# A change to a kernel

A Trainium2 kernel in raw Bass. Each change is traced through the code before it is run; then its result is given, and at the end why.

## The inputs

From the reference program:

~~~python
D_MODEL = 1024
BATCH = 1
SEQ = 256
DEPTH = 2
DEC_BATCH = 8
DEC_SEQ = 1
PAST_LEN = 2048
PAGE_SIZE = 128
N_HEADS = 16
HEAD_DIM = 64
WINDOWS = (128, 512, 2048)
DILATIONS = (1, 4, 16)
N_DGROUPS = 3
BAND = 128
N_BUCKETS = 32
MAX_DISTANCE = 2048
POOL_WINDOWS = (2, 4, 8, 16)
POOL_CH = D_MODEL // 4
POOL_STATE = max(POOL_WINDOWS) - 1
N_EGROUPS = 4
EXPERTS_PER_GROUP = 4
N_EXPERTS = N_EGROUPS * EXPERTS_PER_GROUP
TOP_K = 2
D_EXPERT = D_MODEL // 2
MOE_BLOCK = 1024
N_ATT = (DEPTH + 1) // 2
N_POOL = DEPTH // 2
RMS_EPS = 1e-6
NEG = -1e30
kernel_name = 'hybrid_dilated_pool_hmoe_step'
_drawn_inputs = setup_inputs
def setup_inputs(seed: int = 0) -> dict:
    key = jax.random.key(seed)
    ks = jax.random.split(key, 24)
    def nrm(k, shape, s=1.0):
        return s * jax.random.normal(k, shape, jnp.float32)
    def gain(k, shape):
        return 1.0 + 0.02 * jax.random.normal(k, shape, jnp.float32)
    qkv_cols = N_DGROUPS * 3 * N_HEADS * HEAD_DIM
    hd = N_HEADS * HEAD_DIM
    return {
        'x_prompt': nrm(ks[0], (BATCH, SEQ, D_MODEL)),
        'x_sample': nrm(ks[1], (DEC_BATCH, DEC_SEQ, D_MODEL)),
        'cache_kv_w128': nrm(ks[2], (N_ATT, DEC_BATCH, min(WINDOWS[0], PAST_LEN), 2, N_HEADS, HEAD_DIM)),
        'cache_kv_w512': nrm(ks[3], (N_ATT, DEC_BATCH, min(WINDOWS[1], PAST_LEN), 2, N_HEADS, HEAD_DIM)),
        'cache_kv_w2048': nrm(ks[4], (N_ATT, DEC_BATCH, min(WINDOWS[2], PAST_LEN), 2, N_HEADS, HEAD_DIM)),
        'state_pool': nrm(ks[5], (N_POOL, DEC_BATCH, POOL_STATE, D_MODEL)),
        'w_qkv': nrm(ks[6], (N_ATT, D_MODEL, qkv_cols), D_MODEL ** -0.5),
        'q_norm': gain(ks[7], (N_ATT, N_DGROUPS, HEAD_DIM)),
        'k_norm': gain(ks[8], (N_ATT, N_DGROUPS, HEAD_DIM)),
        'w_o': nrm(ks[9], (N_ATT, hd, D_MODEL), hd ** -0.5),
        'rel_bias': nrm(ks[10], (N_BUCKETS, N_DGROUPS * N_HEADS), 0.1),
        'attn_norm': gain(ks[11], (N_ATT, D_MODEL)),
        'pool_norm': gain(ks[12], (N_POOL, D_MODEL)),
        'pool_w': nrm(ks[13], (N_POOL, len(POOL_WINDOWS), POOL_CH, POOL_CH), POOL_CH ** -0.5),
        'pool_b': nrm(ks[14], (N_POOL, D_MODEL), 0.01),
        'pool_scale': gain(ks[15], (N_POOL, D_MODEL)),
        'ffn_norm': gain(ks[16], (DEPTH, D_MODEL)),
        'router_group_w': nrm(ks[17], (DEPTH, D_MODEL, N_EGROUPS), D_MODEL ** -0.5),
        'router_group_b': nrm(ks[18], (DEPTH, N_EGROUPS), 0.01),
        'router_expert_w': nrm(ks[19], (DEPTH, D_MODEL, N_EXPERTS), D_MODEL ** -0.5),
        'router_expert_b': nrm(ks[20], (DEPTH, N_EXPERTS), 0.01),
        'w_gate': nrm(ks[21], (DEPTH, N_EXPERTS, D_MODEL, D_EXPERT), D_MODEL ** -0.5),
        'w_up': nrm(ks[22], (DEPTH, N_EXPERTS, D_MODEL, D_EXPERT), D_MODEL ** -0.5),
        'w_down': nrm(ks[23], (DEPTH, N_EXPERTS, D_EXPERT, D_MODEL), D_EXPERT ** -0.5),
    }
def setup_inputs(seed=0):
    import zlib
    import numpy as np
    out = dict(_drawn_inputs(seed))
    spreads = {}
    factors = {'q_norm': 3.537,
     'k_norm': 3.595,
     'attn_norm': 2.818,
     'pool_b': 4.857,
     'pool_scale': 11.793,
     'router_expert_b': 19.989,
     'pool_norm': 2.909,
     'ffn_norm': 5.045,
     'router_group_b': 8.0}
    for name, (base, spread) in spreads.items():
        noise = np.random.default_rng([zlib.crc32(name.encode()), seed]).standard_normal(out[name].shape)
        drawn = base * np.exp(spread * noise) if base else spread * noise
        out[name] = __import__('jax').numpy.asarray(drawn.astype(out[name].dtype))
    for name, factor in factors.items():
        out[name] = (out[name] * factor).astype(out[name].dtype)
    return out
~~~

## The kernel

This version passes the check below. Parts that the changes do not touch are left out, as marked.

~~~python
from contextlib import ExitStack
import concourse.bass as bass
from concourse import mybir
ALU = mybir.AluOpType
ACT = mybir.ActivationFunctionType
F32 = mybir.dt.float32
I32 = mybir.dt.int32
AX_X = mybir.AxisListType.X
ds = bass.ds
P = 128
DILATIONS = (1, 4, 16)
WINDOWS = (128, 512, 2048)
POOL_WINDOWS = (2, 4, 8, 16)
NEG = -1e30
RMS_EPS = 1e-6
class Chain:
    def __init__(self, eng, sem):
        self.eng, self.sem, self.base, self.k, self.i, self.per = eng, sem, 0, 0, 0, 0
    def __call__(self, instruction):
        instruction.then_inc(self.sem, 1)
        self.k += 1
        self.eng.wait_ge(self.sem, self.i * self.per + (self.base + self.k))
    def enter(self, i, per, first=0):
        self.base += self.k - first * per
        self.k, self.i, self.per = 0, i, per
    def leave(self, end):
        assert self.k == self.per, (self.k, self.per)
        self.base += end * self.per
        self.k, self.i, self.per = 0, 0, 0
def build(nc, x_prompt, x_sample, cache_w128, cache_w512, cache_w2048, state_pool, w_qkv, q_norm,
# ... lines 31 to 34 left out
    _, SEQ, D = x_prompt.shape
    NS = x_sample.shape[0]
    T = SEQ + NS
    KT = D // P
    G = len(WINDOWS)
    NB, GH = rel_bias.shape
    H = GH // G
    HD = D // H
    PAIRS = H // 2
    BH = NS * H
    NE = w_gate.shape[1]
    FT = w_gate.shape[3] // P
    NG = router_group_w.shape[2]
    EPG = NE // NG
    NR = NG + NE
    LAYERS = w_gate.shape[0]
    STATE = state_pool.shape[2]
    BV = 3 * P
    CW = 512
    SLOT = KT * CW
    TPC = CW // P
    NZ = 3 * KT
    NQK = 2 * KT
    CHUNKS = G * NZ // TPC
    caches = (cache_w128, cache_w512, cache_w2048)
    kv_p, kv_s = (kv128_p, kv512_p, kv2048_p), (kv128_s, kv512_s, kv2048_s)
    HALF = NS // 2
    CAP = 64
    NP = NE // 2
    MAX_ROUNDS = LAYERS * NP * -(-T // CAP)
    assert SEQ == 2 * P and BH == P and KT * P == D and LAYERS == 2 and NZ // TPC == 6
    qkvs_dram = nc.dram_tensor("qkv_of_samples", [NS, 3, G, D], F32, kind="Internal").ap()
    bias_dram = nc.dram_tensor("bias_by_distance", [H, G, BV], F32, kind="Internal").ap()
    with ExitStack() as ctx:
        def sb(name, shape):
            return ctx.enter_context(nc.sbuf_tensor(name, shape, F32))
        def sem(name):
            return ctx.enter_context(nc.semaphore(name))
        ring_lo = sb("ring_lo", [P, 4 * SLOT])
        hT = sb("hT", [P, KT, T])
# ... lines 75 to 78 left out
        ident = sb("ident", [P, P])
        ones = sb("ones", [P, P])
        blockones = sb("blockones", [P, P])
        epsc = sb("epsc", [P, 1])
        NVEC = 6 * KT + 2 * G
# ... lines 84 to 94 left out
        small = sb("small", [P, 64])
        tri = sb("tri", [P, P])
        slot_no = sb("slot_no", [P, CAP])
        rounds_f = sb("rounds_f", [P, LAYERS, NP + 1])
        rounds_i = ctx.enter_context(nc.sbuf_tensor("rounds_i", [1, LAYERS * (NP + 1)], I32))
        same_head = sb("same_head", [BH, H])
        def slot(s):
            if s < 4:
                return ring_lo[:, s * SLOT:(s + 1) * SLOT]
            return region_a[:, (s - 4) * SLOT:(s - 3) * SLOT]
        qk = region_a[:, 0:G * 2 * KT * T].rearrange("p (g w k t) -> p g w k t", g=G, w=2, k=KT)
        v_tok = region_a[:, G * 2 * KT * T:].rearrange("p (b g c) -> p b g c", b=2, g=G)
        def cut(start, shape, region=scratch):
            n = 1
            for s in shape:
                n *= s
            assert start + n <= region.shape[1], (start, n)
            names = "abcd"[:len(shape)]
            v = region[:, start:start + n]
            if len(shape) > 1:
                v = v.rearrange(f"p ({' '.join(names)}) -> p {' '.join(names)}",
                                **{c: s for c, s in zip(names, shape)})
            return v
# ... lines 118 to 147 left out
        y_pair = cut(5120, (D,))
        pick = cut(6144, (3, P))
        pick_gate = cut(6528, (3, P))
        place = cut(6912, (T,))
# ... lines 152 to 154 left out
        gates = cut(8080, (3, NE))
        position = cut(8128, (3, NE))
        pair_at = cut(8176, (2, 3, 2))
# ... lines 158 to 161 left out
        PAD = POOL_WINDOWS[-1]
        A0 = 2 * SLOT
        pw = cut(A0, (KT, D // 4), region_a)
        inv_count = cut(A0 + 2048, (4, SEQ), region_a)
        state = cut(A0 + 3072, (D,), region_a)
        state_sum = cut(A0 + 4096, (4, NS), region_a)
        ext = cut(A0 + 4128, (2, 2, PAD + SEQ), region_a)
        pool_z = cut(A0 + 5216, (KT, T), region_a)
        pool_tok = cut(A0 + 7328, (D,), region_a)
        ybuf = cut(A0 + 8352, (2, T), region_a)
        zs_tmp = cut(A0 + 8880, (2, NS), region_a)
        bank = [ctx.enter_context(nc.psum_tensor(f"bank{n}", [P, 512], F32)) for n in range(8)]
        z_bank = [bank[n] for n in (0, 1, 6, 7)]
        x_landed, consts_landed, vecs_landed = sem("x_landed"), sem("consts_landed"), sem("vecs_landed")
        cache_copied = sem("cache_copied")
        ring_full = [sem(f"ring_full{n}") for n in range(6)]
        dve_own, act_own = sem("dve_own"), sem("act_own")
        setup_done, vecs_turned, bias_made = sem("setup_done"), sem("vecs_turned"), sem("bias_made")
        bias_copied, bias_stored = sem("bias_copied"), sem("bias_stored")
        x_turned, h_filled = sem("x_turned"), sem("h_filled")
        squares_ready, sums_ready = sem("squares_ready"), sem("sums_ready")
        root_ready, u_ready = sem("root_ready"), sem("u_ready")
        z_ready, zsq_ready, zsum_ready = sem("z_ready"), sem("zsq_ready"), sem("zsum_ready")
        zroot_ready, zn_ready, zn_kept = sem("zroot_ready"), sem("zn_ready"), sem("zn_kept")
        z_turned, z_stored, tokens_sent = sem("z_turned"), sem("z_stored"), sem("tokens_sent")
        q_rep_landed = [sem(f"q_rep_landed{n}") for n in range(2)]
# ... lines 188 to 202 left out
        rounds_ready, pick_ready, shifted = sem("rounds_ready"), sem("pick_ready"), sem("shifted")
        gathered, slots_dve, slots_act = sem("gathered"), sem("slots_dve"), sem("slots_act")
        place_made, place_ready, y_half, y_copied = sem("place_made"), sem("place_ready"), sem("y_half"), sem("y_copied")
        spread, spread_added, layer_added = sem("spread"), sem("spread_added"), sem("layer_added")
# ... lines 207 to 217 left out
        ATTN_G, POOL_G, FFN_G, POOL_B, POOL_S = 0, KT, (2 * KT, 3 * KT), 4 * KT, 5 * KT
        QK_G = 6 * KT
        N_CONSTS = 11 + 2 * LAYERS
        SENT_PER_G = 4
        RING_KV = CHUNKS // 3
        RING_WO = RING_KV + 2
# ... lines 224 to 230 left out
        SLOTS = ((2, 3, 4), (5, 0, 1))
        FIRST_USES = (RING_WO + 1, RING_WO + 1, RING_WO, 0, 0, 0)
        def norm_sums(pe, n):
            pe.wait_ge(squares_ready, n + 1)
            for k in range(KT):
                last = nc.tensor.matmul(bank[7][:, 0:T], ones[:], sq[:, k, :], start=(k == 0), stop=(k == KT - 1))
            last.then_inc(sums_ready, 1)
        def norm_root(act_e, n, h_done, count):
            act_e.wait_ge(h_done, count)
            nc.scalar.activation(sq[:, :, :], hT[:], ACT.Square).then_inc(squares_ready, 1)
            act_e.wait_ge(sums_ready, n + 1)
            nc.scalar.activation(rstd[:, 0, :], bank[7][:, 0:T], ACT.Sqrt, bias=epsc[:, 0:1], scale=1.0 / D).then_inc(root_ready, 1)
        def norm_apply(dve, chain, n, gain):
            dve.wait_ge(root_ready, n + 1)
            chain(nc.vector.reciprocal(rstd[:, 1, :], rstd[:, 0, :]))
            for k in range(KT):
                last = nc.vector.scalar_tensor_tensor(out=uT[:, k, :], in0=hT[:, k, :], scalar=vecs[:, gain + k:gain + k + 1],
                                                      in1=rstd[:, 1, :], op0=ALU.mult, op1=ALU.mult)
            last.then_inc(u_ready, 1)
        def all_rounds(eng, layer, one_round, pair_start=None, chain=None):
            eng.wait_ge(rounds_ready, layer + 1)
            with eng.Fori(0, NP) as p:
                first, end = (eng.value_load(rounds_i[0:1, ds(p + (layer * (NP + 1) + n), 1)], min_val=n, max_val=MAX_ROUNDS)
                              for n in range(2))
                if pair_start is not None:
                    chain.enter(p, 2)
                    pair_start(layer, p)
                with eng.Fori(first, end) as q:
                    one_round(q, p)
            if chain is not None:
                chain.leave(NP)
        @block.sync
        def _(sp):
            sp.dma_start(x_tok[:, 0:2, :], x_prompt[0].rearrange("(b p) c -> p b c", p=P)).then_inc(x_landed, 16)
            sp.dma_start(x_tok[0:NS, 2, :], x_sample[:, 0, :]).then_inc(x_landed, 16)
            PIECES = (1, 4, 16)
# ... lines 267 to 271 left out
            def move(g, b, n):
                views = []
                for v in moved[g]:
                    v = v[b] if isinstance(b, int) else v[ds(b, 1)].rearrange("a n x y -> (a n) x y")
                    views.append(v[n] if isinstance(n, int) else v[ds(n, 1)].rearrange("a x y -> (a x) y"))
                sp.dma_start(views[0], views[1]).then_inc(cache_copied, 16)
            N_PIECES = NS * sum(PIECES)
            IN_QKV = 10
# ... lines 280 to 291 left out
            def bias_load(h, b):
                sp.dma_start(bias_t[:, b], bass.AP(tensor=bias_dram.tensor, offset=h * (G * BV),
                                                   ap=[[1, P], [BV, G], [1, SEQ]])).then_inc(bias_landed[b], 16)
# ... lines 295 to 315 left out
            def expert(e, odd, what):
                s = SLOTS[odd][what]
                src = expert_w[what]
                src = src[e] if isinstance(e, int) else src[ds(e, 1)].rearrange("a p k f -> p (a k) f")
                sp.dma_start(slot(s).rearrange("p (k f) -> p k f", k=FT if what == 2 else KT), src).then_inc(ring_full[s], 16)
# ... lines 321 to 356 left out
            def rounds_at(layer, p):
                return sp.value_load(rounds_i[0:1, ds(p + layer * (NP + 1), 1)], min_val=1, max_val=MAX_ROUNDS)
# ... lines 359 to 377 left out
        @block.gpsimd
        def _(pool):
            pool.dma_start(pool_s[0, :, 0:STATE - 1, :].rearrange("b s c -> b (s c)"),
                           state_pool[0, :, 1:STATE, :].rearrange("b s c -> b (s c)")).then_inc(tokens_sent, 16)
            for g in range(G):
                def load_k(b):
                    pool.dma_start(slot(3)[:, b % 4 * D:(b % 4 + 1) * D], k_strided[g][b]).then_inc(k_landed[b % 4], 16)
                def load_q(b):
                    pool.dma_start(q_rep[b % 2][:, :], qkvs_dram[b, 0, ds(g, 1), :].to_broadcast([P, D])).then_inc(q_rep_landed[b % 2], 16)
                for b in range(4):
                    load_k(b)
                for n in range(NQK):
                    pool.wait_ge(zn_ready, g * NZ + n + 1)
                    nc.gpsimd.tensor_copy(qk[:, g, n // KT, n % KT, :], zn[:, n % 4, :]).then_inc(zn_kept, 1)
                    if n == KT + 3:
                        pool.wait_ge(z_stored, g * NZ + KT)
                        pool.dma_start(qkvs_dram[:, 0, g], qkv_s[0:NS, 0, :]).then_inc(q_sent, 16)
                    if n == KT + 5:
                        pool.wait_ge(q_sent, g * 16 + 16)
                        for b in range(2):
                            load_q(b)
                for b in range(NS):
                    pool.wait_ge(scored, g * NS + b + 1)
                    if b + 2 < NS:
                        load_q(b + 2)
                    if b + 4 < NS:
                        load_k(b + 4)
                pool.wait_ge(z_stored, (g + 1) * NZ)
                pool.dma_start(qkvs_dram[:, 1:3, g], qkv_s[0:NS, 1:3, :]).then_inc(rows_sent, 16)
                dst = kv_p[g][0, 0].rearrange("t w h e -> t w (h e)")
                if g == 0:
                    pool.dma_start(dst[:, 0, :], k_tok[1]).then_inc(tokens_sent, 16)
                    for a in range(2):
                        pool.dma_start(dst[a * HD:(a + 1) * HD, 1, :], v_tok[a * HD:(a + 1) * HD, 1, g, :]).then_inc(tokens_sent, 16)
                else:
                    for b in range(2):
                        pool.dma_start(dst[b * P:(b + 1) * P, 0, :], k_tok[b]).then_inc(tokens_sent, 16)
                    pool.dma_start(dst[:, 1, :].rearrange("(b p) c -> p b c", p=P), v_tok[:, :, g, :]).then_inc(tokens_sent, 16)
                pool.wait_ge(rows_sent, g * 16 + 16)
                pool.dma_start(kv_s[g][0, :, kv_s[g].shape[2] - 1].rearrange("b w h e -> b w (h e)"),
                               qkv_s[0:NS, 1:3, :]).then_inc(tokens_sent, 16)
            def stage_qk(pair, u):
                one = ds(pair, 1)
                for blk in range(2):
                    nc.gpsimd.tensor_copy(q_st[:, u, :, blk * P:(blk + 1) * P][:, :, ::-1],
                                          qk[:, :, 0, one, blk * P:(blk + 1) * P].rearrange("p g a t -> p (g a) t"))
                nc.gpsimd.tensor_copy(k_st[:, u], qk[:, :, 1, one, 0:SEQ].rearrange("p g a t -> p (g a) t")).then_inc(qk_staged, 1)
            def stage_v(pair, u):
                nc.gpsimd.tensor_copy(v_st[:, u].rearrange("p b (g c) -> p b g c", g=G),
                                      v_tok[:, :, :, ds(pair * P, P)]).then_inc(v_staged, 1)
            pool.wait_ge(tokens_sent, 16 * SENT_PER_G * G + 16)
            for pair in range(2):
                stage_qk(pair, pair)
            pool.wait_ge(sample_done, 1)
            for pair in range(2):
                stage_v(pair, pair)
            with pool.Fori(1, PAIRS // 2) as i:
                for u in range(2):
                    pool.wait_ge(scores_ready, i * 4 + (2 * u - 2))
                    stage_qk(i * 2 + u, u)
                    pool.wait_ge(pv_ready, i * 4 + (2 * u - 2))
                    stage_v(i * 2 + u, u)
        @block.scalar
        def _(ac):
            dma = ac.dma_start
            dma(ident[:], c_ident).then_inc(consts_landed, 16)
            dma(bucket_p[0:NB + 1, :, :], c_bucket_prompt).then_inc(consts_landed, 16)
            dma(bucket_s[:], c_bucket_sample.rearrange("g n k -> n g k")).then_inc(consts_landed, 16)
            dma(tab[0:NB, :], rel_bias).then_inc(consts_landed, 16)
            dma(same_batch[:], c_same_batch).then_inc(consts_landed, 16)
            dma(rank[:], c_rank[:, 0:NE]).then_inc(consts_landed, 16)
            dma(slot_no[:], c_rank[:, NE:NE + CAP]).then_inc(consts_landed, 16)
            dma(same_head[:], c_rank[:, NE + CAP:]).then_inc(consts_landed, 16)
            dma(tri[:], c_tri).then_inc(consts_landed, 16)
            for at, v in ((ATTN_G, attn_norm[0]), (POOL_G, pool_norm[0]), (POOL_B, pool_b[0]), (POOL_S, pool_scale[0])):
                dma(vec_rows[at:at + KT, :], v.rearrange("(k p) -> k p", p=P)).then_inc(vecs_landed, 16)
            dma(vec_rows[FFN_G[0]:FFN_G[0] + 2 * KT, :], ffn_norm.rearrange("l (k p) -> (l k) p", p=P)).then_inc(vecs_landed, 16)
            for w, v in enumerate((q_norm, k_norm)):
# ... lines 456 to 468 left out
            with ac.Fori(0, G) as g:
                for s in range(NZ + 4):
# ... lines 471 to 480 left out
                    if s >= 4:
# ... lines 482 to 491 left out
                        if what == 2:
                            nc.scalar.activation(v_tok[:, :, ds(g, 1), at].rearrange("p b a c -> p (b a) c"),
                                                 src[:, 0:2 * P].rearrange("p (b c) -> p b c", b=2), ACT.Copy)
                        nc.scalar.activation(qkv_s[0:NS, what, at], src[0:NS, 2 * P:3 * P], ACT.Copy).then_inc(z_stored, 1)
            ac.wait_ge(rows_sent, 16 * G)
            ac.wait_ge(q_sent, 16 * G)
# ... lines 498 to 505 left out
            nc.scalar.activation(s_rows[:, :, :], s_rows[:, :, :], ACT.Exp, bias=small[:, 36:37],
                                 accum_out=small[:, 37:38]).then_inc(s_exp_ready, 1)
            def step(i, s, live, behind):
                h = i * 4 + s
                if live:
# ... lines 511 to 514 left out
                    nc.scalar.activation(probs[:, b, G * P:], probs[:, b, G * P:], ACT.Exp,
                                         bias=small[:, 8 * b + 2:8 * b + 3], accum_out=small[:, 8 * b + 4:8 * b + 5]).then_inc(exps_ready, 1)
                if s % 2 == 0 and behind >= 4:
                    pair, u = i * 2 + (s // 2 - 2), s // 2 % 2
# ... lines 519 to 523 left out
                if 1 <= behind <= H:
                    b = (s - 1) % 2
                    ac.wait_ge(pt_ready, h)
                    nc.scalar.activation(probsT[:, b, 4 * P:8 * P], bank[4][:, :], ACT.Copy)
                    nc.scalar.activation(probsT[:, b, 8 * P:], bank[5][:, 0:P], ACT.Copy).then_inc(pt_copied_act, 1)
            for s in range(4):
                step(0, s, True, s)
# ... lines 531 to 542 left out
            for layer in range(LAYERS):
# ... lines 544 to 551 left out
                for b in range(3):
                    n = P if b < 2 else NS
                    ac.wait_ge(u_turned, 6 * layer + 2 * b + 2)
                    nc.scalar.activation(u_tok[0:n, b, D // 2:], bank[2 * b + 1][0:n, :], ACT.Copy).then_inc(u_tok_act, 1)
                for which in range(2):
                    ac.wait_ge(router_arg, 2 * layer + which + 1)
                    v = rt[:, 1, :, 0:NG] if which == 0 else rt[:, 12, :, 0:1]
                    nc.scalar.activation(v, v, ACT.Exp).then_inc(router_exp, 1)
                def one_round(q, p):
                    ac.wait_ge(place_made, q + 1)
                    nc.scalar.activation(place, bank[6][:, 0:T], ACT.Copy).then_inc(place_ready, 1)
                    ac.wait_ge(gathered, q * 2 + 2)
                    nc.scalar.activation(u_slots[:, KT // 2:, :], bank[1].rearrange("p (k n) -> p k n", n=P), ACT.Copy).then_inc(slots_act, 1)
                    for e in range(2):
                        rows = slice(e * CAP, (e + 1) * CAP)
                        ac.wait_ge(up_ready[e], q + 1)
                        nc.scalar.activation(silu[rows], bank[2][rows, :], ACT.Silu).then_inc(silu_ready, 1)
                    for a in range(2):
                        ac.wait_ge(y_half, q * 2 + (a + 1))
                        nc.scalar.activation(y_pair[:, a * 512:(a + 1) * 512], bank[4 + a][:, :], ACT.Copy).then_inc(y_copied, 1)
                all_rounds(ac, layer, one_round)
            ac.wait_ge(pool_sent, 32)
        @block.vector
        def _(dve):
# ... lines 576 to 591 left out
            for k in range(KT):
                dve.wait_ge(x_turned, k + 1)
                vec.tensor_copy(hT[:, k, :], bank[k % 4][:, 0:T]).then_inc(h_filled, 1)
            dve.wait_ge(bias_made, 1)
            for g in range(G):
# ... lines 597 to 602 left out
            with dve.Fori(0, G) as g:
                chain.enter(g, NQK + 1 + NS)
                chain(vec.tensor_copy(gains[:], vecs[:, ds(g * 2 + QK_G, 2)]))
                for n in range(NZ):
# ... lines 607 to 610 left out
                    if n < NQK:
                        dve.wait_ge(zroot_ready, g * NQK + (n + 1))
                        chain(vec.reciprocal(zri[:, n % 2, :], zr[:, n % 2, :]))
                        vec.scalar_tensor_tensor(out=zn[:, n % 4, :], in0=z_bank[n % 4][:, 0:T], scalar=gains[:, n // KT:n // KT + 1],
                                                 in1=zri[:, n % 2, :], op0=ALU.mult, op1=ALU.mult).then_inc(zn_ready, 1)
                    else:
                        dve.wait_ge(z_ready, g * NZ + (n + 1))
                        vec.tensor_copy(zn[:, n % 4, :], z_bank[n % 4][:, 0:T]).then_inc(zn_ready, 1)
                    b = n - (NZ - 2 - NS)
                    if 0 <= b < NS:
# ... lines 621 to 624 left out
                        vec.tensor_reduce(out=s_keys[:, ds(g, 1), b * H:(b + 1) * H].rearrange("p a h -> p (a h)"),
                                          in_=k_tile.rearrange("p (h e) -> p h e", e=HD), axis=AX_X, op=ALU.add).then_inc(scored, 1)
                dve.wait_ge(z_turned, g * NZ + NZ)
                dve.wait_ge(zn_kept, g * NQK + NQK)
# ... lines 629 to 696 left out
            def wide(v, n):
                return v.to_broadcast([P, 3, n])
            def router(layer):
                lg, le = logits[:, :, 0:NG], logits[:, :, NG:]
                r = [rt[:, n] for n in range(16)]
                for b in range(3):
                    n = P if b < 2 else NS
                    dve.wait_ge(u_turned, 6 * layer + 2 * b + 1)
                    vec.tensor_copy(u_tok[0:n, b, 0:D // 2], bank[2 * b][0:n, :]).then_inc(u_tok_dve, 1)
                chain(vec.memset(logits[:, 2, :], 0.0))
                dve.wait_ge(logits_made, layer + 1)
                vec.tensor_copy(logits[:, 0:2, :], bank[6][:, 0:2 * NR].rearrange("p (t n) -> p t n", t=2))
                chain(vec.tensor_copy(logits[0:NS, 2, :], bank[6][0:NS, 2 * NR:3 * NR]))
                gmax = r[0][:, :, 0:1]
                chain(vec.tensor_reduce(out=gmax, in_=lg, axis=AX_X, op=ALU.max))
                vec.tensor_tensor(r[1][:, :, 0:NG], lg, wide(gmax, NG), ALU.subtract).then_inc(router_arg, 1)
                chain(vec.tensor_tensor(r[2][:, :, 0:NG], lg, wide(gmax, NG), ALU.is_equal))
                rk = rank[:, :].rearrange("p (a n) -> p a n", a=1)
                chain(vec.tensor_tensor(r[2][:, :, 0:NG], r[2][:, :, 0:NG], rk[:, :, 0:NG].to_broadcast([P, 3, NG]), ALU.mult))
                chain(vec.tensor_reduce(out=r[3][:, :, 0:1], in_=r[2][:, :, 0:NG], axis=AX_X, op=ALU.max))
                chain(vec.tensor_tensor(r[2][:, :, 0:NG], r[2][:, :, 0:NG], wide(r[3][:, :, 0:1], NG), ALU.is_equal))
                for g in range(NG):
                    last = vec.tensor_copy(r[4][:, :, g * EPG:(g + 1) * EPG], wide(r[2][:, :, g:g + 1], EPG))
                chain(last)
                chain(vec.tensor_tensor(r[5], le, r[4], ALU.mult))
                chain(vec.tensor_scalar(r[4], r[4], -1.0, -NEG, ALU.add, ALU.mult))
                chain(vec.tensor_tensor(r[5], r[5], r[4], ALU.add))
                def first_of_largest(src, top, out):
                    chain(vec.tensor_reduce(out=top, in_=src, axis=AX_X, op=ALU.max))
                    chain(vec.tensor_tensor(out, src, wide(top, NE), ALU.is_equal))
                    chain(vec.tensor_tensor(out, out, rk.to_broadcast([P, 3, NE]), ALU.mult))
                    chain(vec.tensor_reduce(out=r[3][:, :, 0:1], in_=out, axis=AX_X, op=ALU.max))
                    chain(vec.tensor_tensor(out, out, wide(r[3][:, :, 0:1], NE), ALU.is_equal))
                first_of_largest(r[5], r[6][:, :, 0:1], r[7])
                chain(vec.tensor_scalar(r[8], r[7], 2 * NEG, None, ALU.mult))
                chain(vec.tensor_tensor(r[8], r[8], r[5], ALU.add))
                first_of_largest(r[8], r[9][:, :, 0:1], r[10])
                vec.tensor_tensor(r[12][:, :, 0:1], r[9][:, :, 0:1], r[6][:, :, 0:1], ALU.subtract).then_inc(router_arg, 1)
                dve.wait_ge(router_exp, 2 * layer + 2)
                chain(vec.tensor_reduce(out=r[11][:, :, 0:1], in_=r[1][:, :, 0:NG], axis=AX_X, op=ALU.add))
                chain(vec.tensor_scalar(r[13][:, :, 0:1], r[12][:, :, 0:1], 1.0, None, ALU.add))
                chain(vec.tensor_tensor(r[13][:, :, 0:1], r[13][:, :, 0:1], r[11][:, :, 0:1], ALU.mult))
                chain(vec.reciprocal(r[14][:, :, 0:1], r[13][:, :, 0:1]))
                chain(vec.tensor_tensor(r[15][:, :, 0:1], r[14][:, :, 0:1], r[12][:, :, 0:1], ALU.mult))
                vec.tensor_tensor(chosen, r[7], r[10], ALU.add).then_inc(chosen_ready, 1)
                chain(vec.tensor_tensor(r[7], r[7], wide(r[14][:, :, 0:1], NE), ALU.mult))
                chain(vec.tensor_tensor(r[10], r[10], wide(r[15][:, :, 0:1], NE), ALU.mult))
                chain(vec.tensor_tensor(gates, r[7], r[10], ALU.add))
                dve.wait_ge(positions_made, layer + 1)
                chain(vec.memset(position[:, 2, :], 0.0))
                vec.tensor_tensor(position[:, 0:2, :], bank[6][:, 64:64 + 2 * NE].rearrange("p (b e) -> p b e", b=2), chosen[:, 0:2, :], ALU.mult)
                chain(vec.tensor_tensor(position[0:NS, 2, :], bank[6][0:NS, 64 + 2 * NE:64 + 3 * NE], chosen[0:NS, 2, :], ALU.mult))
                chain(vec.tensor_scalar(position, position, -1.0, None, ALU.add))
                chain(vec.tensor_reduce(out=pair_max, in_=bank[6][:, 128:128 + NE].rearrange("p (n a) -> p n a", a=2), axis=AX_X, op=ALU.max))
                chain(vec.tensor_scalar(pair_rounds, pair_max, float(CAP), 1.0, ALU.is_gt, ALU.add))
                for full in range(2 * CAP, T, CAP):
                    chain(vec.scalar_tensor_tensor(out=pair_rounds, in0=pair_max, scalar=float(full), in1=pair_rounds, op0=ALU.is_gt, op1=ALU.add))
                rf = rounds_f[:, layer, :]
                chain(vec.tensor_copy(rf[:, 0:1], rounds_f[:, 0, NP:]) if layer else vec.memset(rf[:, 0:1], 0.0))
                for p in range(NP):
                    chain(vec.tensor_tensor(rf[:, p + 1:p + 2], rf[:, p:p + 1], pair_rounds[:, p:p + 1], ALU.add))
                vec.tensor_copy(rounds_i[0:1, layer * (NP + 1):(layer + 1) * (NP + 1)], rounds_f[0:1, layer, :]).then_inc(rounds_ready, 1)
            def pair_start(layer, p):
                e = p * 2
                chain(vec.tensor_copy(pair_at[:, 0], position[:, :, ds(e, 2)]))
                chain(vec.tensor_copy(pair_at[:, 1], gates[:, :, ds(e, 2)]))
                vec.memset(small[:, 62:63], 0.0)
            def one_round(q, p):
                for b in range(3):
                    n = P if b < 2 else NS
                    for e in range(2):
                        at = slice(e * CAP, (e + 1) * CAP)
                        vec.tensor_scalar(pick_gate[0:n, b, at], slot_no[0:n, :], pair_at[0:n, 0, b, e:e + 1], pair_at[0:n, 1, b, e:e + 1],
                                          ALU.is_equal, ALU.mult)
                        last = vec.tensor_scalar(pick[0:n, b, at], slot_no[0:n, :], pair_at[0:n, 0, b, e:e + 1], None, ALU.is_equal)
                last.then_inc(pick_ready, 1)
                dve.wait_ge(pick_ready, q + 1)
                vec.tensor_scalar(pair_at[:, 0], pair_at[:, 0], -float(CAP), None, ALU.add).then_inc(shifted, 1)
                dve.wait_ge(shifted, q + 1)
                dve.wait_ge(gathered, q * 2 + 1)
                vec.tensor_copy(u_slots[:, 0:KT // 2, :], bank[0].rearrange("p (k n) -> p k n", n=P)).then_inc(slots_dve, 1)
                for e in range(2):
                    rows = slice(e * CAP, (e + 1) * CAP)
                    dve.wait_ge(silu_ready, q * 2 + (e + 1))
                    vec.tensor_tensor(hid_rows[rows], bank[3][rows, :], silu[rows], ALU.mult).then_inc(hid_rows_ready, 1)
                    dve.wait_ge(hid_turned, q * 2 + (e + 1))
                    vec.tensor_copy(hid[:, :, e, :], bank[0][:, e * FT * CAP:(e + 1) * FT * CAP].rearrange("p (f n) -> p f n", f=FT)).then_inc(hid_ready, 1)
                for m in range(KT):
                    dve.wait_ge(spread, q * KT + (m + 1))
                    vec.tensor_tensor(hT[:, m, :], bank[6 + m % 2][:, 0:T], hT[:, m, :], ALU.add).then_inc(spread_added, 1)
            def experts(layer):
                dve.wait_ge(rounds_ready, layer + 1)
                all_rounds(dve, layer, one_round, pair_start, chain)
                vec.memset(small[:, 61:62], 0.0).then_inc(layer_added, 1)
            norm_apply(dve, chain, 1, FFN_G[0])
            router(0)
            experts(0)
            norm_apply(dve, chain, 2, POOL_G)
            dve.wait_ge(u_ready, 3)
            dve.wait_ge(pool_landed, 16 * 7)
            chain(vec.memset(ext[:, :, :, 0:PAD], 0.0))
            for gi, win in enumerate(POOL_WINDOWS):
                u2 = uT[:, 2 * gi:2 * gi + 2, 0:SEQ]
# ... lines 800 to 810 left out
                vec.scalar_tensor_tensor(out=pool_z[:, 2 * gi:2 * gi + 2, SEQ:], in0=zs_tmp, scalar=1.0 / win, in1=us,
                                         op0=ALU.mult, op1=ALU.subtract).then_inc(pooled, 1)
                dve.wait_ge(pooled, gi + 1)
            for a in range(2):
# ... lines 815 to 817 left out
            for m in range(KT):
                dve.wait_ge(pool_y_ready, m + 1)
                chain(vec.tensor_scalar(ybuf[:, m % 2, :], bank[1 + m % 2][:, 0:T], vecs[:, POOL_B + m:POOL_B + m + 1],
                                        vecs[:, POOL_S + m:POOL_S + m + 1], ALU.add, ALU.mult))
                vec.tensor_tensor(hT[:, m, :], hT[:, m, :], ybuf[:, m % 2, :], ALU.add).then_inc(pool_y_added, 1)
            norm_apply(dve, chain, 3, FFN_G[1])
            router(1)
# ... lines 825 to 831 left out
        def _(pe):
# ... lines 833 to 835 left out
            pe.wait_ge(vecs_landed, 16 * (5 + 4 * G))
            nc.tensor.transpose(bank[7][:, 0:NVEC], vec_rows[:], ident[0:NVEC, 0:NVEC]).then_inc(vecs_turned, 1)
            pe.wait_ge(x_landed, 32)
            for k in range(KT):
                if k >= 4:
                    pe.wait_ge(h_filled, k - 3)
                for b in range(2):
                    nc.tensor.transpose(bank[k % 4][:, b * P:(b + 1) * P], x_tok[:, b, k * P:(k + 1) * P], ident[:])
                nc.tensor.transpose(bank[k % 4][:, SEQ:T], x_tok[0:NS, 2, k * P:(k + 1) * P], ident[0:NS, 0:NS]).then_inc(x_turned, 1)
            for g in range(G):
                last = mm(bank[4 + g][0:H, 0:BV], tab[:, g * H:(g + 1) * H], bucket_p[0:NB + 1, g, :], start=True, stop=True)
# ... lines 847 to 964 left out
            def router(layer, n_norm):
                pe.wait_ge(u_ready, n_norm + 1)
                for b in range(3):
                    n = P if b < 2 else NS
                    out = bank[6][0:n, b * NR:(b + 1) * NR]
                    for k in range(KT):
                        mm(out, uT[:, k, b * P:b * P + n], wr[:, layer, k, :], start=(k == 0), stop=False)
                    last = mm(out, ones[0:1, 0:n], brow[:, layer, :], start=False, stop=True)
                last.then_inc(logits_made, 1)
                for b in range(3):
                    n = P if b < 2 else NS
                    for k in range(KT):
                        last = nc.tensor.transpose(bank[2 * b + k // 4][0:n, k % 4 * P:(k % 4 + 1) * P], uT[:, k, b * P:b * P + n], ident[:])
                        if k % 4 == 3:
                            last.then_inc(u_turned, 1)
                pe.wait_ge(chosen_ready, layer + 1)
                sizes = (P, P, NS)
                for b in range(3):
                    out = bank[6][0:sizes[b], 64 + b * NE:64 + (b + 1) * NE]
                    for a in range(b + 1):
                        w = tri if a == b else ones
                        mm(out, w[0:sizes[a], 0:sizes[b]], chosen[0:sizes[a], a, :], start=(a == 0), stop=(a == b))
                for a in range(3):
                    last = mm(bank[6][:, 128:128 + NE], ones[0:sizes[a], :], chosen[0:sizes[a], a, :], start=(a == 0), stop=(a == 2))
                last.then_inc(positions_made, 1)
                pe.wait_ge(u_tok_dve, 3 * layer + 3)
                pe.wait_ge(u_tok_act, 3 * layer + 3)
            weights = [(slot(a).rearrange("p (k f) -> p k f", k=KT), slot(b).rearrange("p (k f) -> p k f", k=KT),
                        slot(c).rearrange("p (k f) -> p k f", k=FT)) for a, b, c in SLOTS]
            def one_round(q, p, layer):
                def weights_there(s):
                    pe.wait_ge(ring_full[s], p * 16 + 16 * (layer * NP + FIRST_USES[s] + 1))
                pe.wait_ge(pick_ready, q + 1)
                sizes = (P, P, NS)
                for m in range(KT):
                    for b in range(3):
                        last = mm(bank[m // 4][:, m % 4 * P:(m % 4 + 1) * P], u_tok[0:sizes[b], b, m * P:(m + 1) * P],
                                  pick[0:sizes[b], b, :], start=(b == 0), stop=(b == 2))
                    if m % 4 == 3:
                        last.then_inc(gathered, 1)
                for b in range(3):
                    last = nc.tensor.transpose(bank[6][:, b * P:b * P + sizes[b]], pick_gate[0:sizes[b], b, :], ident[0:sizes[b], 0:sizes[b]])
                last.then_inc(place_made, 1)
                pe.wait_ge(slots_dve, q + 1)
                pe.wait_ge(slots_act, q + 1)
                def turn_hidden(e):
                    rows = slice(e * CAP, (e + 1) * CAP)
                    pe.wait_ge(hid_rows_ready, q * 2 + (e + 1))
                    for f in range(FT):
                        at = (e * FT + f) * CAP
                        if f == 0:
                            mm(bank[0][:, at:at + CAP], hid_rows[rows, f * P:(f + 1) * P], ident[rows, rows], start=True, stop=True)
                        else:
                            last = nc.tensor.transpose(bank[0][:, at:at + CAP], hid_rows[rows, f * P:(f + 1) * P], ident[rows, rows])
                    last.then_inc(hid_turned, 1)
                def down(e, a):
                    weights_there(SLOTS[e][2])
                    pe.wait_ge(hid_ready, q * 2 + (e + 1))
                    for f in range(FT):
                        last = mm(bank[4 + a][e * CAP:(e + 1) * CAP, :], hid[:, f, e, :], weights[e][2][:, f, a * 512:(a + 1) * 512],
                                  start=(f == 0), stop=(f == FT - 1))
                    return last
                for e in range(2):
                    rows = slice(e * CAP, (e + 1) * CAP)
                    for w in range(2):
                        weights_there(SLOTS[e][w])
                        for k in range(KT):
                            last = mm(bank[2 + w][rows, :], u_slots[:, k, rows], weights[e][w][:, k, :], start=(k == 0), stop=(k == KT - 1))
                        if e == 1 and w == 0:
                            turn_hidden(0)
                    last.then_inc(up_ready[e], 1)
                down(0, 0)
                turn_hidden(1)
                down(0, 1).then_inc(down_even_done, 1)
                down(1, 0).then_inc(y_half, 1)
                down(1, 1).then_inc(y_half, 1)
                pe.wait_ge(place_ready, q + 1)
                for m in range(KT):
                    if m % 4 == 0:
                        pe.wait_ge(y_copied, q * 2 + (m // 4 + 1))
                    if m >= 2:
                        pe.wait_ge(spread_added, q * KT + (m - 1))
                    mm(bank[6 + m % 2][:, 0:T], y_pair[:, m * P:(m + 1) * P], place, start=True, stop=True).then_inc(spread, 1)
            def experts(layer):
                all_rounds(pe, layer, lambda q, p: one_round(q, p, layer))
            norm_sums(pe, 1)
            router(0, 1)
            experts(0)
            norm_sums(pe, 2)
            pe.wait_ge(pool_landed, 16 * 7)
            for k in range(KT):
                last = mm(bank[0][:, k * NS:(k + 1) * NS], state[0:NS * STATE, k * P:(k + 1) * P], state_sum[0:NS * STATE, k // 2, :], start=True, stop=True)
# ... lines 1057 to 1072 left out
            experts(1)
            pe.wait_ge(layer_added, LAYERS)
            for b in range(3):
                n = P if b < 2 else NS
# ... lines 1077 to 1080 left out
def constants():
# ... lines 1082 to 1085 left out
    def bucket(dist):
        df = np.maximum(dist, exact).astype(np.float32)
        large = exact + (np.log(df / np.float32(exact)) / np.float32(math.log(max_distance / exact))
                         * np.float32(n_buckets - exact)).astype(np.int32)
        return np.where(dist < exact, dist, np.minimum(large, n_buckets - 1))
# ... lines 1091 to 1101 left out
    rank = np.tile(np.concatenate([16 - np.arange(16), np.arange(64)]).astype(np.float32), (P, 1))
    rank = np.concatenate([rank, np.tile(np.eye(16, dtype=np.float32), (ns, 1))], 1)
# ... lines 1104 to 1112 left out
_INS = ['x_prompt', 'x_sample', 'cache_kv_w128', 'cache_kv_w512', 'cache_kv_w2048', 'state_pool', 'w_qkv', 'q_norm',
        'k_norm', 'w_o', 'rel_bias', 'attn_norm', 'pool_norm', 'pool_w', 'pool_b', 'pool_scale', 'ffn_norm',
        'router_group_w', 'router_group_b', 'router_expert_w', 'router_expert_b', 'w_gate', 'w_up', 'w_down']
_OUTS = [(1, 256, 1024), (8, 1, 1024), (1, 1, 128, 2, 16, 64), (1, 1, 256, 2, 16, 64), (1, 1, 256, 2, 16, 64),
         (1, 1, 15, 1024), (1, 8, 128, 2, 16, 64), (1, 8, 512, 2, 16, 64), (1, 8, 2048, 2, 16, 64), (1, 8, 15, 1024)]
def kernel(**inputs):
# ... lines 1119 to 1125 left out
    for name, a in given:
        arrays[f"in_{name}_dram"] = a
        args.append(nc.dram_tensor(f"in_{name}_dram", a.shape, _mybir.dt.from_np(a.dtype), kind="ExternalInput").ap())
    for i, shape in enumerate(_OUTS):
        args.append(nc.dram_tensor(f"out_{i}_dram", shape, _mybir.dt.float32, kind="ExternalOutput").ap())
# ... lines 1131 to 1134 left out
~~~

## The check

Each version is built for the chip and then run in the instruction-level simulator with its race detector on. The run must end, and the outputs must be finite and agree with the reference within bounds. A version can fail by a data race, a semaphore race, a deadlock, NaN or inf, wrong values, a read of memory that it has not written, or a refusal by the build. The simulator fills memory that was never written with NaN and refuses most reads of bytes that still belong to an earlier tile.

## Change 1, to the kernel above

~~~diff
--- before.py
+++ after.py
@@ -171,11 +171,12 @@
         ybuf = cut(A0 + 8352, (2, T), region_a)
         zs_tmp = cut(A0 + 8880, (2, NS), region_a)
         bank = [ctx.enter_context(nc.psum_tensor(f"bank{n}", [P, 512], F32)) for n in range(8)]
+        spread_bank = [bank[n] for n in (2, 3, 6, 7)]
         z_bank = [bank[n] for n in (0, 1, 6, 7)]
         x_landed, consts_landed, vecs_landed = sem("x_landed"), sem("consts_landed"), sem("vecs_landed")
         cache_copied = sem("cache_copied")
         ring_full = [sem(f"ring_full{n}") for n in range(6)]
-        dve_own, act_own = sem("dve_own"), sem("act_own")
+        dve_own, pool_own = sem("dve_own"), sem("pool_own")
         setup_done, vecs_turned, bias_made = sem("setup_done"), sem("vecs_turned"), sem("bias_made")
         bias_copied, bias_stored = sem("bias_copied"), sem("bias_stored")
         x_turned, h_filled = sem("x_turned"), sem("h_filled")
@@ -437,6 +438,33 @@
                     stage_qk(i * 2 + u, u)
                     pool.wait_ge(pv_ready, i * 4 + (2 * u - 2))
                     stage_v(i * 2 + u, u)
+            chain = Chain(pool, pool_own)
+            def carry(place):
+                return nc.gpsimd.tensor_tensor(small[:, place:place + 1], epsc[:, 0:1], epsc[:, 0:1], ALU.add)
+            def pair_start(layer, p):
+                e = p * 2
+                chain(nc.gpsimd.tensor_copy(pair_at[:, 0], position[:, :, ds(e, 2)]))
+                chain(nc.gpsimd.tensor_copy(pair_at[:, 1], gates[:, :, ds(e, 2)]))
+                carry(56)
+            def one_round(q, p):
+                pool.wait_ge(place_made, q + 1)
+                carry(57)
+                for b in range(3):
+                    n = P if b < 2 else NS
+                    for e in range(2):
+                        at = slice(e * CAP, (e + 1) * CAP)
+                        nc.gpsimd.tensor_scalar(pick_gate[0:n, b, at], slot_no[0:n, :], pair_at[0:n, 0, b, e:e + 1],
+                                                pair_at[0:n, 1, b, e:e + 1], ALU.is_equal, ALU.mult)
+                        last = nc.gpsimd.tensor_scalar(pick[0:n, b, at], slot_no[0:n, :], pair_at[0:n, 0, b, e:e + 1], None, ALU.is_equal)
+                last.then_inc(pick_ready, 1)
+                pool.wait_ge(pick_ready, q + 1)
+                carry(58)
+                nc.gpsimd.tensor_scalar(pair_at[:, 0], pair_at[:, 0], -float(CAP), None, ALU.add).then_inc(shifted, 1)
+                pool.wait_ge(shifted, q + 1)
+                carry(59)
+            carry(55).then_inc(place_made, 1)
+            for layer in range(LAYERS):
+                all_rounds(pool, layer, one_round, pair_start, chain)
         @block.scalar
         def _(ac):
             dma = ac.dma_start
@@ -558,10 +586,10 @@
                     v = rt[:, 1, :, 0:NG] if which == 0 else rt[:, 12, :, 0:1]
                     nc.scalar.activation(v, v, ACT.Exp).then_inc(router_exp, 1)
                 def one_round(q, p):
-                    ac.wait_ge(place_made, q + 1)
-                    nc.scalar.activation(place, bank[6][:, 0:T], ACT.Copy).then_inc(place_ready, 1)
                     ac.wait_ge(gathered, q * 2 + 2)
                     nc.scalar.activation(u_slots[:, KT // 2:, :], bank[1].rearrange("p (k n) -> p k n", n=P), ACT.Copy).then_inc(slots_act, 1)
+                    ac.wait_ge(place_made, q + 2)
+                    nc.scalar.activation(place, bank[6][:, 0:T], ACT.Copy).then_inc(place_ready, 1)
                     for e in range(2):
                         rows = slice(e * CAP, (e + 1) * CAP)
                         ac.wait_ge(up_ready[e], q + 1)
@@ -756,23 +784,7 @@
                 for p in range(NP):
                     chain(vec.tensor_tensor(rf[:, p + 1:p + 2], rf[:, p:p + 1], pair_rounds[:, p:p + 1], ALU.add))
                 vec.tensor_copy(rounds_i[0:1, layer * (NP + 1):(layer + 1) * (NP + 1)], rounds_f[0:1, layer, :]).then_inc(rounds_ready, 1)
-            def pair_start(layer, p):
-                e = p * 2
-                chain(vec.tensor_copy(pair_at[:, 0], position[:, :, ds(e, 2)]))
-                chain(vec.tensor_copy(pair_at[:, 1], gates[:, :, ds(e, 2)]))
-                vec.memset(small[:, 62:63], 0.0)
             def one_round(q, p):
-                for b in range(3):
-                    n = P if b < 2 else NS
-                    for e in range(2):
-                        at = slice(e * CAP, (e + 1) * CAP)
-                        vec.tensor_scalar(pick_gate[0:n, b, at], slot_no[0:n, :], pair_at[0:n, 0, b, e:e + 1], pair_at[0:n, 1, b, e:e + 1],
-                                          ALU.is_equal, ALU.mult)
-                        last = vec.tensor_scalar(pick[0:n, b, at], slot_no[0:n, :], pair_at[0:n, 0, b, e:e + 1], None, ALU.is_equal)
-                last.then_inc(pick_ready, 1)
-                dve.wait_ge(pick_ready, q + 1)
-                vec.tensor_scalar(pair_at[:, 0], pair_at[:, 0], -float(CAP), None, ALU.add).then_inc(shifted, 1)
-                dve.wait_ge(shifted, q + 1)
                 dve.wait_ge(gathered, q * 2 + 1)
                 vec.tensor_copy(u_slots[:, 0:KT // 2, :], bank[0].rearrange("p (k n) -> p k n", n=P)).then_inc(slots_dve, 1)
                 for e in range(2):
@@ -783,11 +795,11 @@
                     vec.tensor_copy(hid[:, :, e, :], bank[0][:, e * FT * CAP:(e + 1) * FT * CAP].rearrange("p (f n) -> p f n", f=FT)).then_inc(hid_ready, 1)
                 for m in range(KT):
                     dve.wait_ge(spread, q * KT + (m + 1))
-                    vec.tensor_tensor(hT[:, m, :], bank[6 + m % 2][:, 0:T], hT[:, m, :], ALU.add).then_inc(spread_added, 1)
+                    vec.tensor_tensor(hT[:, m, :], spread_bank[m % 4][:, 0:T], hT[:, m, :], ALU.add).then_inc(spread_added, 1)
             def experts(layer):
                 dve.wait_ge(rounds_ready, layer + 1)
-                all_rounds(dve, layer, one_round, pair_start, chain)
-                vec.memset(small[:, 61:62], 0.0).then_inc(layer_added, 1)
+                all_rounds(dve, layer, one_round)
+                vec.memset(small[:, 62:63], 0.0).then_inc(layer_added, 1)
             norm_apply(dve, chain, 1, FFN_G[0])
             router(0)
             experts(0)
@@ -1002,11 +1014,12 @@
                                   pick[0:sizes[b], b, :], start=(b == 0), stop=(b == 2))
                     if m % 4 == 3:
                         last.then_inc(gathered, 1)
-                for b in range(3):
-                    last = nc.tensor.transpose(bank[6][:, b * P:b * P + sizes[b]], pick_gate[0:sizes[b], b, :], ident[0:sizes[b], 0:sizes[b]])
-                last.then_inc(place_made, 1)
                 pe.wait_ge(slots_dve, q + 1)
                 pe.wait_ge(slots_act, q + 1)
+                for b in range(3):
+                    last = mm(bank[6][:, b * P:b * P + sizes[b]], pick_gate[0:sizes[b], b, :], ident[0:sizes[b], 0:sizes[b]],
+                              start=True, stop=True)
+                last.then_inc(place_made, 1)
                 def turn_hidden(e):
                     rows = slice(e * CAP, (e + 1) * CAP)
                     pe.wait_ge(hid_rows_ready, q * 2 + (e + 1))
@@ -1042,9 +1055,9 @@
                 for m in range(KT):
                     if m % 4 == 0:
                         pe.wait_ge(y_copied, q * 2 + (m // 4 + 1))
-                    if m >= 2:
-                        pe.wait_ge(spread_added, q * KT + (m - 1))
-                    mm(bank[6 + m % 2][:, 0:T], y_pair[:, m * P:(m + 1) * P], place, start=True, stop=True).then_inc(spread, 1)
+                    if m >= 4:
+                        pe.wait_ge(spread_added, q * KT + (m - 3))
+                    mm(spread_bank[m % 4][:, 0:T], y_pair[:, m * P:(m + 1) * P], place, start=True, stop=True).then_inc(spread, 1)
             def experts(layer):
                 all_rounds(pe, layer, lambda q, p: one_round(q, p, layer))
             norm_sums(pe, 1)
~~~

### Trace

1. The hunks, in order.
 - Declarations: `spread_bank` = banks 2, 3, 6, 7. Semaphore `act_own` is replaced by `pool_own`.
 - GpSimd block: gains a chain, `carry` (writes `small` 55 to 59, reads `epsc`), `pair_start`, and `one_round` writing `pick`, `pick_gate` and `pair_at`. An extra first increment goes to `place_made`.
 - Scalar: the `place` copy moves behind `slots_act` and waits `place_made >= q + 2`.
 - Vector: loses `pair_start` and the pick block with its waits on `pick_ready` and `shifted`. Its adds read `spread_bank[m % 4]`, and the closing memset moves from column 61 to 62.
 - Tensor: the `pick_gate` turn becomes `mm`, placed after the `slots_dve`/`slots_act` waits. The spread uses four banks with `spread_added >= q*KT + (m - 3)`.

2. Names. `Chain(pool, pool_own)` uses the new semaphore. Any use of `act_own` would sit in left-out lines; none is printed. The old printed kernel declares it only. `carry(place)` shadows `place` inside itself only, harmlessly.

3. Chain arithmetic on GpSimd. `enter(p, 2)` starts at base 0, so the two copies wait for 2p+1 and 2p+2. `leave(8)` finds k = 2 = per and sets base 16. Layer 1 then waits for 16+2p+1 and 16+2p+2. Each pair increments exactly twice, since `carry(56)` has no increment. The Vector chain no longer enters or leaves here; its k simply continues with i = 0, per = 0, and all its calls in the routers are outside loops.

4. Who writes what GpSimd reads?
 - `position` and `gates` come from Vector, chained before `rounds_i`, whose copy raises `rounds_ready`. `all_rounds` waits for `layer + 1` on GpSimd before `value_load`.
 - `slot_no` is a DMA load that Vector read at this same place before. Vector's wait for it precedes `rounds_ready`, so GpSimd inherits it.
 - `epsc` is written in setup, in left-out lines. GpSimd has passed many `zn_ready` waits by then, which follow setup on Vector and Scalar.

5. `place_made` by hand. `carry(55)` makes it 1.
 - q=0: GpSimd waits for 1, builds picks, `pick_ready` = 1. Tensor gathers, waits for slots, does the three products, `place_made` = 2. Scalar waits for 2.
 - q=1: GpSimd waits for 2, Tensor makes 3, Scalar waits for 3.
 - Last q = N-1: GpSimd N, Tensor N+1, Scalar N+1.
 Two engines increment it. Could Tensor's increment stand in for GpSimd's? Tensor's first one needs `pick_ready` 1, which comes after GpSimd's wait on its own increment. They are strictly ordered, and no wait has two possible sources.

6. Are `pick` and `pick_gate` free when GpSimd rewrites them for q+1? `place_made` = q+2 is raised by the last product reading `pick_gate`, issued after all gathers reading `pick`. The Trainium skill's TensorE page says matmuls start and complete in program order. Both reads are over.

7. GpSimd against itself. The GPSIMD page warns that consecutive Pool instructions are no barrier between cores when partitions differ. Every read here is on its own partition, and in addition `pick_ready` is awaited before the shift, `shifted` before the next round or pair, and each copy by the chain. `pair_at[:, 1]` is rewritten only after `pick_ready` of the last round. The `carry` columns repeat only with such waits between. This closes.

8. Legality. The new GpSimd compute operands are all SBUF fp32: `pair_at`, `position`, `gates`, `slot_no`, `pick`, `pick_gate`, `small`, `epsc`. None is PSUM. Pointer scalars share one dtype and the partition range 0:n. The `mm` for b=2 has 8 contraction partitions and 8 columns, writing bank 6 columns 256:264; total 264 fp32 fits 512. It computes `pick_gate.T @ ident`, the same result as the transpose.

9. The removed Vector block used to make `pick_ready` prove that Vector had finished round q-1. What now protects the banks at the gather? Bank 0 was last read by Vector's `hid` copy for e=1, and `down(1, 0)` waits `hid_ready >= 2q+2`. Bank 1 was last read by Scalar under `slots_act`, awaited by Tensor in the same round. In the first round of a layer, `u_tok_dve` and `u_tok_act` at 3*layer+3 cover both banks.

10. Bank 6 at the place products: the last reader is Vector's add of m=6 in round q-1. Had the turn stayed before the slot waits, nothing would cover it. It now follows `slots_dve >= q+1`, raised by a Vector copy issued after all eight adds of q-1; the PSUM page calls the Vector queue strict FIFO, with engine-attached updates firing on completion. First round: Vector's reads of bank 6 in the router precede `rounds_ready`.

11. Banks 2 and 3 are new to the spread. Gate/up of round q+1 write them after `slots_dve` q+2, so after the adds. Spread m=0 (bank 2) follows Scalar's Silu reads: Tensor waited `hid_rows_ready` 2q+2, which follows `silu_ready` 2q+2. Spread m=1 (bank 3) follows Vector's `hid_rows` read under that same count.

12. Spread waits. m=0..3 use banks 2, 3, 6, 7 without `spread_added`. Bank 6 at m=2 needs Scalar's `place` read gone: `place_ready >= q+1`. Bank 7 at m=3 needs m=7 of q-1 added: `slots_dve`. m=4 waits 8q+1 (m=0 added), m=5 8q+2, m=7 8q+4 (m=3 added). Vector reads `spread_bank[m % 4]`, the same index.

13. Vector's own `hT`. Add m in round q+1 follows `spread`, which follows `slots_dve` q+2, which follows add m of round q. `silu` rewritten by Scalar waits `up_ready`, behind the same `slots_dve`. `u_slots` half 0 is rewritten after `gathered` 2q+1, behind Tensor's older reads. `place` is rewritten after `place_made` q+2, behind the previous spreads.

14. Deadlock? Scalar q: `gathered`, `slots_act`, then `place_made`. Tensor: gather, slots, place, gate/up. Neither waits on something the other issues later. GpSimd needs only Tensor's previous round. All engines take the same `rounds_i` bounds, with at least one round per pair.

15. Layer boundary. Vector rewrites `position` and `gates` in layer 1 while GpSimd could still read layer 0? The copies for pair 7 are chained before its picks, then `pick_ready`, Tensor, `spread`, Vector. The final shift writes only `pair_at`, which Vector no longer touches. `layer_added` follows all adds. Banks 1 and 2 in the pool layer lie behind `squares_ready`, which needs the finished `hT`.

16. `small` columns 55 to 59: `carry(55)` runs while attention uses `small` (columns 2 to 15 printed, 36 and 37 in the sample step). Whether a left-out line uses 55 is not visible; printed ones do not.

17. Forecast: no fault is found. The riskiest new access is the place product into bank 6 now that `pick_ready` no longer speaks for Vector; it is closed by `pe.wait_ge(slots_dve, q + 1)`. Residual doubt lies in unseen uses of `small` and `act_own`, and in a semaphore raised by two engines. A pass is expected.

Verdict before the run: it passes the check (chance of passing: 83 in 100).

### Result

The version passed the check.

## Why change 1 passed

A near version deadlocked:

~~~text
DeadlockException: Deadlock detected!
simulate(): machine quiescent with 32 timeline(s) still parked — deadlock:
  core 0 I-1539: parked on SemWait { wait: SyncWait { sync_type: semaphore, id: 179, ant_name: Some("place_made"), wait_mode: sem_ge_reg, wait_value: None, wait_reg: Some("Activation_tmp_1536") }, receive_overhead_ns: 8 }
  core 0 I-2470: parked on SemWait { wait: SyncWait { sync_type: semaphore, id: 193, ant_name: Some("silu_ready"), wait_mode: sem_ge_reg, wait_value: None, wait_reg: Some("DVE_tmp_2465") }, receive_overhead_ns: 7 }
[cut]
~~~

From that version to this one:

~~~diff
--- before.py
+++ after.py
@@ -587,8 +587,8 @@
                     nc.scalar.activation(v, v, ACT.Exp).then_inc(router_exp, 1)
                 def one_round(q, p):
+                    ac.wait_ge(gathered, q * 2 + 2)
+                    nc.scalar.activation(u_slots[:, KT // 2:, :], bank[1].rearrange("p (k n) -> p k n", n=P), ACT.Copy).then_inc(slots_act, 1)
                     ac.wait_ge(place_made, q + 2)
                     nc.scalar.activation(place, bank[6][:, 0:T], ACT.Copy).then_inc(place_ready, 1)
-                    ac.wait_ge(gathered, q * 2 + 2)
-                    nc.scalar.activation(u_slots[:, KT // 2:, :], bank[1].rearrange("p (k n) -> p k n", n=P), ACT.Copy).then_inc(slots_act, 1)
                     for e in range(2):
                         rows = slice(e * CAP, (e + 1) * CAP)
~~~

The change could most easily break where Scalar and Tensor now wait on each other inside one round. Tensor issues `pe.wait_ge(slots_act, q + 1)` before the `mm` products of `pick_gate` that raise `place_made`. Scalar first waits for `gathered`, issues the `u_slots` copy that raises `slots_act`, and only then runs `ac.wait_ge(place_made, q + 2)`. The gathers depend on neither, so the round proceeds.

The near version had those two Scalar pairs swapped. At q=0 `place_made` is 1 from `carry(55)`. Scalar waits for 2 before its copy, while Tensor waits for `slots_act` 1 before the product that makes 2. The message names I-1539, parked on `place_made` with an Activation register. I-2470 is parked on `silu_ready` with a DVE register, and that count comes from Scalar's later Silu. Tensor's own parked wait is likely in the cut part. The deciding rule comes from the code: each engine's waits stand in its stream ahead of what follows.

Moving the product behind the slot waits matters too: the `slots_dve` wait is what covers bank 6. `slots_dve` q+1 follows Vector's adds of round q-1, which read banks 2, 3, 6 and 7. `pick_ready` now comes from GpSimd and no longer proves that those adds ended. The Trainium skill's PSUM page has Vector's queue strict FIFO.

On a chip. No chip run of this version is shown, and a pass in the simulator leaves that open.

The trace in hindsight. The forecast was right. Step 14 decided it: it lists Scalar's order as `gathered`, `slots_act`, then `place_made`, the order the near version lacked. Step 10 gave the reason for the product's new place. Step 16 is false in "columns 2 to 15 printed": with b at 0 or 1, the printed `small` columns there are 2, 4, 10 and 12. Steps 2 and 16 rested partly on left-out lines for `act_own` and column 55, step 4 for the `slot_no` wait and `epsc`, and step 15 for what `norm_root` waits on. The pass settles, for the simulator, the doubts about unseen uses and about `place_made` raised by two engines.

To carry over. When a matmul is moved behind waits on another engine's copies, check that this engine issues those copies before it waits for that matmul's semaphore, and run the first round with real counts.
